# A change to a kernel

A Trainium2 kernel in raw Bass. Each change is traced through the code before it is run; then its result is given, and at the end why.

## The inputs

From the reference program:

~~~python
D_MODEL = 1024
BATCH = 1
SEQ = 1024
DEPTH = 2
CTX_LEN = 256
GRID_W = 64
Q_BLOCK = 128
ROPE_BASE = 10000.0
EPS = 1e-6
GQA_HEADS = 8
GQA_KV_HEADS = 2
GQA_HEAD_DIM = 64
MLA_HEADS = 8
MLA_Q_RANK = 256
MLA_KV_RANK = 128
MLA_NOPE_DIM = 64
MLA_ROPE_DIM = 32
MLA_V_DIM = 64
ATTN_WIDTH = GQA_HEADS * GQA_HEAD_DIM + MLA_HEADS * MLA_V_DIM
ATTN_SPLITS = (GQA_HEADS * GQA_HEAD_DIM, GQA_KV_HEADS * GQA_HEAD_DIM, GQA_KV_HEADS * GQA_HEAD_DIM,
               MLA_Q_RANK, MLA_KV_RANK, MLA_ROPE_DIM, ATTN_WIDTH)
ATTN_IN = (GQA_HEADS + 2 * GQA_KV_HEADS) * GQA_HEAD_DIM + MLA_Q_RANK + MLA_KV_RANK + MLA_ROPE_DIM + ATTN_WIDTH
HY_WIDTH = D_MODEL
HY_ORDER = 2
HY_SHORT = 3
HY_BANDS = 16
HY_EMB = 1 + 2 * HY_BANDS
HY_FFN = 64
HY_FAST_DECAY = 0.3
HY_SLOW_DECAY = 1.5
HY_DECAY_TARGET = 1e-2
CONV_CH = D_MODEL // 2
CONV_WIDTH = 31
SB_HEADS = 8
SB_HEAD_DIM = 64
SB_WIDTH = SB_HEADS * SB_HEAD_DIM
EV_IN = 2 * CONV_CH + 3 * SB_WIDTH
EV_OUT_IN = CONV_CH + SB_WIDTH
def setup_inputs(seed=0):
    out = dict(first_inputs(seed))
    for name, value in second_inputs(seed + 1).items():
        if name != "x":
            out[name + "_2"] = value
    return out
def setup_inputs(seed=0):
    import zlib
    import numpy as np
    out = dict(_drawn_inputs(seed))
    spreads = {}
    factors = {'attn_q_norm': 5.718,
     'attn_k_norm': 7.489,
     'mla_q_norm': 6.615,
     'hy_conv_b': 17.534,
     'hy_freq': 4.135,
     'ev_dw_b_2': 3.386,
     'ev_ln_b_2': 4.556,
     'ev_q_g_2': 3.668,
     'ev_k_g_2': 5.114,
     'od_rg_b_2': 25.375,
     'od_ig_b_2': 8.0,
     'hy_ffn_b2': 3.209}
    for name, (base, spread) in spreads.items():
        noise = np.random.default_rng([zlib.crc32(name.encode()), seed]).standard_normal(out[name].shape)
        drawn = base * np.exp(spread * noise) if base else spread * noise
        out[name] = __import__('jax').numpy.asarray(drawn.astype(out[name].dtype))
    for name, factor in factors.items():
        out[name] = (out[name] * factor).astype(out[name].dtype)
    return out
~~~

## The kernel

This version passes the check below. Parts that the changes do not touch are left out, as marked.

~~~python
from contextlib import ExitStack
import math
import numpy as np
import concourse.bass as bass
from concourse import mybir
F32 = mybir.dt.float32
I32 = mybir.dt.int32
ALU = mybir.AluOpType
ACT = mybir.ActivationFunctionType
AX = mybir.AxisListType
P = 128
D = 1024
KT = D // P
L = 1024
TT = L // P
NC = 512
CTX = 256
EPS = 1e-6
GQ, GKV, HD = 8, 2, 64
MH, MQR, MKR = 8, 256, 128
NOPE, ROPE = 64, 32
QD = NOPE + ROPE
# ... lines 23 to 29 left out
KEYS = CTX + L
# ... lines 31 to 35 left out
def signals(n):
    return n + START
def tools(nc, ctx, tag):
    used, fresh = [], []
    def sb(name, shape, dt=F32):
        return ctx.enter_context(nc.sbuf_tensor(f"{tag}_{name}", shape, dt))
    def pb(name, shape, dt=F32):
        return ctx.enter_context(nc.psum_tensor(f"{tag}_{name}", shape, dt))
    def sem(name, software=False):
        if software:
            fresh.append(nc.alloc_semaphore(f"{tag}_{name}"))
            return fresh[-1]
        used.append(ctx.enter_context(nc.semaphore(f"{tag}_{name}")))
        return used[-1]
# ... lines 50 to 74 left out
    def __init__(self, eng, sem, start=0):
        self.eng, self.sem, self.start, self.n = eng, sem, start, 0
# ... lines 77 to 82 left out
        sb, pb, sem, begin = tools(nc, ctx, "const")
# ... lines 84 to 91 left out
def stage_modulations(nc, d, svec):
    S, Q = 2, MODS_AT_ONCE
    per = 3 * D // NC
    groups = 2 * per // Q
    with ExitStack() as ctx:
        sb, pb, sem, begin = tools(nc, ctx, "mod")
# ... lines 98 to 105 left out
        with nc.Block() as block:
            @block.sync
            def _(sp):
# ... lines 109 to 111 left out
                for g in range(groups):
# ... lines 113 to 116 left out
                    for j in range(Q):
                        layer, c = divmod(g * Q + j, per)
                        cols = slice(c * NC, (c + 1) * NC)
# ... lines 120 to 125 left out
            def _(act):
# ... lines 127 to 130 left out
                for g in range(groups):
                    s = g % S
                    act.wait_ge(summed, signals(g + 1))
                    for j in range(Q):
                        at = (g * Q + j) * NC
# ... lines 136 to 158 left out
    for kt in range(KT):
# ... lines 160 to 163 left out
def norm_transpose(nc, tag, ident, src, shift, scale, norm_w, hT):
    SL = 4
    with ExitStack() as ctx:
        sb, pb, sem, begin = tools(nc, ctx, tag)
# ... lines 168 to 170 left out
        cols = sb("cols", [P, 3, KT])
# ... lines 172 to 181 left out
        turned, out_act, out_dve = sem("turned"), sem("out_act"), sem("out_dve")
# ... lines 183 to 263 left out
def attention_project(nc, tag, d, ident, src, n_tiles, key0, vec, with_queries):
    S = 2
    HK, HMQ, HMK = GQ, GQ + GKV, GQ + GKV + MH
# ... lines 267 to 274 left out
    NCH, NU = len(chunks), len(ups)
# ... lines 276 to 278 left out
    h0 = 0 if with_queries else HK
    e0 = HMQ if with_queries else HMK
    q_stores, kv_stores = 3, 3
    with ExitStack() as ctx:
        sb, pb, sem, begin = tools(nc, ctx, tag)
# ... lines 284 to 288 left out
        cols, gain = sb("cols", [P, 3, KT]), sb("gain", [P, KT])
# ... lines 290 to 297 left out
        low, lowT = sb("low", [P, MQR + MKR]), sb("lowT", [P, 3, P])
# ... lines 299 to 303 left out
        turn = pb("turn", [P, 2, 4, P])
# ... lines 305 to 313 left out
        sqd, meand, rstd, normed, turned = (sem(n) for n in ("sqd", "meand", "rstd", "normed", "turned"))
# ... lines 315 to 326 left out
        def before(n, s):
            return (n, 0) if s else (n - 1, 1)
# ... lines 329 to 341 left out
        with nc.Block() as block:
            @block.sync
            def _(sp):
                def load_x(n, s):
                    sp.wait_ge(normed, signals(n * S + (s + 1)))
                    at = bass.ds(n * (S * P) + s * P, P) if not isinstance(n, int) else slice((n * S + s) * P, (n * S + s + 1) * P)
                    sp.dma_start(x[:, s, :], src[at, :]).then_inc(x_in[s], 16)
                def load_rope(n, s):
                    sp.wait_ge(heads_ready, signals(n * S + (s + 1)))
                    a = n * (S * P) + (s * P + key0)
                    at = bass.ds(a, P) if not isinstance(n, int) else slice(a, a + P)
                    sp.dma_start(rope_a[:, s, :, :], d["k_rope_a"][at, :, :]).then_inc(rope_in[s], 16)
                    sp.dma_start(rope_m[:, s, :, :], d["k_rope_m"][at, :, :]).then_inc(rope_in[s], 16)
                def store(n, s):
# ... lines 356 to 358 left out
                    keys = bass.ds(a + key0, P) if not isinstance(n, int) else slice(a + key0, a + key0 + P)
# ... lines 360 to 375 left out
                for dst, v, count in ((w_head[:, 0:GQ, :], "attn_q_norm", GQ), (w_head[:, GQ:, :], "attn_k_norm", GKV)):
                    sp.dma_start(dst, row(d[v][0], P).unsqueeze(1).to_broadcast([P, count, HD])).then_inc(cols_in, 16)
# ... lines 378 to 400 left out
            def _(pool):
                nc.gpsimd.memset(eps[:, :], EPS).then_inc(consts, 1)
                nc.gpsimd.memset(neg_half[:, :], -0.5).then_inc(consts, 1)
                nc.gpsimd.memset(inv_n[:, 0:GQ + GKV], 1.0 / HD).then_inc(consts, 1)
# ... lines 405 to 414 left out
                def back(n, s):
                    t = n * S + s
                    pool.wait_ge(head_ms, signals(t + 1))
                    nc.gpsimd.tensor_tensor(hms[:, :], hms[:, :], eps[:, :], ALU.add).then_inc(head_added, 1)
                    pool.wait_ge(head_added, signals(t + 1))
                    nc.gpsimd.tensor_tensor(hr[:, :], hms[:, :], neg_half[:, :], ALU.pow).then_inc(head_r, 1)
# ... lines 421 to 427 left out
            def _(act):
# ... lines 429 to 439 left out
                def project(n, s, c):
# ... lines 441 to 447 left out
                    part = acc[:, (s * NCH + c) % 2, 0:b - a]
                    if a < C_GATE:
                        nc.scalar.activation(proj[:, s, a:b], part, ACT.Copy).then_inc(copied, 1)
                    else:
                        nc.scalar.activation(gate[:, s, a - C_GATE:b - C_GATE], part, ACT.Silu).then_inc(copied, 1)
                def expand(n, s):
# ... lines 454 to 457 left out
                    for u, (kind, a, b) in enumerate(ups):
                        act.wait_ge(expanded, signals(t * NU + (u + 1)))
                        part = up[:, u % 2, 0:b - a]
                        if kind == "q":
                            nc.scalar.activation(flat[:, HMQ * QD + a:HMQ * QD + b], part, ACT.Copy,
                                                 scale=QD ** -0.5).then_inc(up_copied, 1)
                        else:
# ... lines 465 to 467 left out
                            nc.scalar.activation(values[:, s, GKV + h:GKV + h + m, :], both[:, :, NOPE:],
                                                 ACT.Copy).then_inc(up_copied, 1)
                def empty(n, s, g):
                    if g == 1 and with_queries:
                        act.wait_ge(q_out[s], signals(n * (16 * q_stores)))
                    act.wait_ge(h_turned, signals((n * S + s) * NG + (g + 1)))
                    m = len(groups[g - 1])
                    nc.scalar.activation(headsT[:, s, 4 * (g - 1):4 * (g - 1) + m, :], hturn[0:QD, 1, 0:m, :],
                                         ACT.Copy).then_inc(h_emptied[1], 1)
# ... lines 477 to 499 left out
            def _(dve):
                LINKS = 16
                dve.sem_inc(normed, S)
                dve.sem_inc(heads_ready, S)
# ... lines 504 to 521 left out
                def back(n, s):
# ... lines 523 to 537 left out
                    nc.vector.tensor_tensor(hms[:, h0:12], hss[:, h0:12], inv_n[:, h0:12], ALU.mult).then_inc(head_ms, 1)
# ... lines 539 to 575 left out
                def empty(n, s):
                    t = n * S + s
                    if with_queries:
                        dve.wait_ge(q_out[s], signals(n * (16 * q_stores)))
                    for g in range(2, NG, 2):
                        dve.wait_ge(h_turned, signals(t * NG + (g + 1)))
                        m = len(groups[g - 1])
                        nc.vector.tensor_copy(headsT[:, s, 4 * (g - 1):4 * (g - 1) + m, :],
                                              hturn[0:QD, 0, 0:m, :]).then_inc(h_emptied[0], 1)
# ... lines 585 to 587 left out
                def step(n, s, prev, next):
# ... lines 589 to 592 left out
                    if prev:
                        empty(*before(n, s))
                    if next:
                        modulate(*after(n, s))
                def finish(n, s):
                    back(n, s)
                    empty(n, s)
                schedule(dve, prepare, step, finish)
            @block.tensor
            def _(pe):
                def turn_tokens(n, s):
                    t = n * S + s
                    pe.wait_ge(normed, signals(t + (S + 1)))
                    for half, emptied in enumerate((hT_act, hT_dve)):
                        pe.wait_ge(emptied, signals(t))
                        for j in range(4):
                            kt = half * 4 + j
                            last = nc.tensor.transpose(turn[:, half, j, :], xn[:, kt * P:(kt + 1) * P], ident[:, :])
# ... lines 611 to 623 left out
                def turn_low(n, s):
# ... lines 625 to 627 left out
                    for j in range(3):
                        last = nc.tensor.transpose(hturn[:, 0, j, :], low[:, j * P:(j + 1) * P], ident[:, :])
                    last.then_inc(h_turned, 1)
                def expand(n, s):
# ... lines 632 to 634 left out
                    for u, (kind, a, b) in enumerate(ups):
# ... lines 636 to 643 left out
                def turn_heads(n, s, g):
# ... lines 645 to 648 left out
                    for j, h in enumerate(groups[g - 1]):
                        last = nc.tensor.transpose(hturn[0:QD, g % 2, j, :], heads[:, h, :], ident[:, :])
                    last.then_inc(h_turned, 1)
                def heads_part(n, s, c):
                    for part in after_chunk[c]:
                        if part == "low":
                            turn_low(n, s)
                        elif part == "expand":
                            expand(n, s)
                        else:
                            turn_heads(n, s, part)
                def step(n, s, prev, next):
                    for c in range(NCH):
                        project(n, s, c)
                        if prev and c in after_chunk:
                            heads_part(*before(n, s), c)
                        if next and c == NCH - 2:
                            turn_tokens(*after(n, s))
                def finish(n, s):
                    for c in after_chunk:
                        heads_part(n, s, c)
                pe.sem_inc(copied, 2)
                pe.sem_inc(up_copied, 2)
                schedule(pe, turn_tokens, step, finish)
def stage_attention_project(nc, d, ident):
    attention_project(nc, "ctx", d, ident, d["ctx"][0], CTX // P, 0, 1, False)
    attention_project(nc, "lat", d, ident, d["x"][0], L // P, CTX, 0, True)
def stage_attention(nc, d, ident):
    KTL = KEYS // P
# ... lines 678 to 705 stand in the diff
                with eng.Fori(0, seg[3]) as i:
                    body(i + n0, i, seg)
                n0 += seg[3]
        NPAIRS = sum(seg[3] for seg in SEGMENTS)
        begin()
        with nc.Block() as block:
            @block.sync
            def _(sp):
# ... lines 714 to 724 stand in the diff
            @block.gpsimd
            def _(pool):
                def body(n, i, seg):
                    for s in range(2):
                        pool.wait_ge(o_done, signals(n * PAIR + (s + 1) * TT))
                        cols = bass.ds(i * (2 * HD) + (seg[0] + s) * HD, HD)
                        pool.dma_start(d["o0"][:, cols].rearrange("(t p) e -> p t e", p=P), o[:, s, :, :])\
                            .then_inc(stored[s], 16)
                    for s in range(2):
                        pool.wait_ge(stored[s], n * 16 + 16)
                        pool.sem_inc(o_free[s], 1)
                pairs(pool, body)
            def bodies(eng, body):
                with eng.Fori(0, NPAIRS - 1) as n:
                    body(n, True)
                body(NPAIRS - 1, False)
            @block.scalar
# ... lines 742 to 763 stand in the diff
            def _(dve):
                def maximum(n, j):
                    dve.wait_ge(scored, signals(n * PAIR + (j + 1)))
                    nc.vector.tensor_reduce(nmax[:, j % 2:j % 2 + 1], scores[:, j % 2, 0:KEYS], AX.X, ALU.max,
# ... lines 768 to 843 stand in the diff
    front(0, 0)
    with eng.Fori(0, n_tiles // 2 - 1) as i:
        front(i, 1)
        back(i, 0)
        front(i + 1, 0)
        back(i, 1)
    front(n_tiles // 2 - 1, 1)
    back(n_tiles // 2 - 1, 0)
    back(n_tiles // 2 - 1, 1)
def project_out(nc, tag, ident, src, gate, w, gain, resid, dst, final_w=None):
    S = 2
    planes = len(src.shape) == 3
    with ExitStack() as ctx:
        sb, pb, sem, begin = tools(nc, ctx, tag)
        weights = sb("weights", [P, KT, D])
        a, g, x = sb("a", [P, S, D]), sb("g", [P, S, D]), sb("x", [P, S, D])
        aT = sb("aT", [P, S, KT, P])
        y = sb("y", [P, S, D])
        gain_row, final_row = sb("gain_row", [P, D]), sb("final_row", [P, D])
        junk, ss, r = sb("junk", [P, D]), sb("ss", [P, S]), sb("r", [P, S])
        eps, neg_half = sb("eps", [P, 1]), sb("neg_half", [P, 1])
        turn = pb("turn", [P, 2, 4, P])
        acc = pb("acc", [P, 2, NC])
        w_in = [sem(f"w_in{c}") for c in range(2)]
# ... lines 868 to 870 left out
        gated, turned, aT_act, aT_dve, product, scaled, summed, done, sqd, added, rstd = (
            sem(n) for n in ("gated", "turned", "aT_act", "aT_dve", "product", "scaled", "summed", "done", "sqd",
                             "added", "rstd"))
        a_loads = 2 if gate is not None else 1
        begin()
        with nc.Block() as block:
            @block.sync
            def _(sp):
                def load_a(n, s):
# ... lines 880 to 885 left out
                    if gate is not None:
# ... lines 887 to 890 left out
                def store(n, s):
                    if final_w is not None:
# ... lines 893 to 903 left out
                if final_w is not None:
                    sp.dma_start(final_row[:, :], row(final_w, P)).then_inc(rows_in, 16)
                with sp.Fori(0, TT // S - 1) as i:
# ... lines 907 to 915 left out
            def _(pool):
# ... lines 917 to 919 left out
                if final_w is not None:
                    with pool.Fori(0, TT // S) as i:
# ... lines 922 to 927 left out
            def _(act):
                def front(n, s):
# ... lines 930 to 932 left out
                    nc.scalar.activation(aT[:, s, 0:4, :], turn[:, 0, :, :], ACT.Copy).then_inc(aT_act, 1)
                def back(n, s):
                    t = n * S + s
                    if final_w is not None:
                        act.wait_ge(summed, signals(t + (S + 1)))
                        nc.scalar.activation(junk[:, :], y[:, s, :], ACT.Square, scale=D ** -0.5,
                                             accum_out=ss[:, s:s + 1]).then_inc(sqd, 1)
                two_halves(act, TT, front, back)
            @block.vector
            def _(dve):
                dve.sem_inc(summed, S)
                dve.sem_inc(scaled, 2)
# ... lines 945 to 948 left out
                def front(n, s):
# ... lines 950 to 952 left out
                    nc.vector.tensor_copy(aT[:, s, 4:KT, :], turn[:, 1, :, :]).then_inc(aT_dve, 1)
                def back(n, s):
                    t = n * S + s
                    dve.wait_ge(rows_in, signals(16 if final_w is None else 32))
                    dve.wait_ge(stored[s], signals(n * 16))
                    for c in range(2):
                        half = slice(c * NC, (c + 1) * NC)
                        dve.wait_ge(product, signals(t * 2 + (2 * S + c + 1)))
                        nc.vector.tensor_tensor(y[:, s, half], acc[:, c, :], gain_row[:, half], ALU.mult).then_inc(scaled, 1)
# ... lines 962 to 980 left out
            def _(pe):
                pe.sem_inc(product, 2 * S)
                pe.sem_inc(turned, 2 * S)
                def front(n, s):
# ... lines 985 to 990 left out
                    for half, emptied in enumerate((aT_act, aT_dve)):
                        pe.wait_ge(emptied, signals(t))
# ... lines 993 to 996 left out
                def back(n, s):
                    t = n * S + s
                    pe.wait_ge(aT_act, signals(t + 1))
                    pe.wait_ge(aT_dve, signals(t + 1))
                    for c in range(2):
                        pe.wait_ge(w_in[c], signals(16))
                        pe.wait_ge(scaled, signals(t * 2 + (c + 1)))
                        for kt in range(KT):
                            mm = nc.tensor.matmul(acc[:, c, :], aT[:, s, kt, :], weights[:, kt, c * NC:(c + 1) * NC],
                                                  start=(kt == 0), stop=(kt == KT - 1))
                        mm.then_inc(product, 1)
                two_halves(pe, TT, front, back)
HY_PARTS = 3
HY_FFN, HY_BANDS = 64, 16
HY_EMB = 1 + 2 * HY_BANDS
PH = 4
CCH = 256
PASSES = 2 * D // CCH
MT = L // PH // P
TILES = PH * MT
QP = D // CCH
TAPS = 3
def stage_hyena_project(nc, d, ident, hT, svec):
    CH_TILES = D // P
    with ExitStack() as ctx:
        sb, pb, sem, begin = tools(nc, ctx, "hyp")
# ... lines 1023 to 1027 left out
        Q, MOD_GROUPS = MODS_AT_ONCE, 2 * HY_PARTS
        m_weights, m_bias, m_rows = sb("m_weights", [P, KT, Q * NC]), sb("m_bias", [P, NC]), sb("m_rows", [P, NC])
        acc = pb("acc", [P, 2, L])
        turn = pb("turn", [P, 2, 4, P])
# ... lines 1032 to 1035 left out
        taps_in, product, centred, sides, conved, turned, uT_act, uT_dve = (
            sem(n) for n in ("taps_in", "product", "centred", "sides", "conved", "turned", "uT_act", "uT_dve"))
# ... lines 1038 to 1044 left out
        with nc.Block() as block:
            @block.sync
            def _(sp):
# ... lines 1048 to 1051 left out
                def load(i, s):
                    sp.wait_ge(product, signals(i * CH_TILES + (s + 1) * HALF_TILES))
                    sp.dma_start(weights[:, s, :, :], wv[:, :, bass.ds(i * D + s * NC, NC)]).then_inc(w_in[s], 16)
# ... lines 1055 to 1071 left out
            def _(pool):
                per = 6 * D // (Q * NC)
                for g in range(MOD_GROUPS):
                    layer, at = g // per, g % per * Q * NC
                    pool.wait_ge(m_product, signals(g))
                    wv2 = d["mod_w_2"][layer].rearrange("(p kt) n -> p kt n", kt=KT)
                    pool.dma_start(m_weights[:, :, :], wv2[:, :, at:at + Q * NC]).then_inc(m_in, 16)
                    if g:
# ... lines 1080 to 1084 left out
                        pool.sem_inc(m_free, 1)
                    for j in range(Q):
                        cols = slice(at + j * NC, at + (j + 1) * NC)
                        pool.dma_start(m_bias[32 * j:32 * (j + 1), :], row(d["mod_b_2"][layer, cols], 32)).then_inc(m_in, 16)
# ... lines 1089 to 1100 left out
            def _(act):
                def centre(i, m):
# ... lines 1103 to 1106 left out
                    nc.scalar.activation(u[:, s, :], acc[:, s, :], ACT.Identity, bias=bias[:, bass.ds(q, 1)],
                                         scale=taps[:, 1, bass.ds(q, 1)]).then_inc(centred, 1)
                def empty(i, m):
                    q = i * CH_TILES + m
                    s = m % 2
                    act.wait_ge(turned, signals(q * 2 + 1))
                    act.wait_ge(part_out[s], signals(i * (16 * HALF_TILES) + 16 * (m // 2)))
                    nc.scalar.activation(uT[:, s, 0:4, :], turn[:, 0, :, :], ACT.Copy).then_inc(uT_act, 1)
# ... lines 1115 to 1125 left out
            def _(dve):
# ... lines 1127 to 1135 left out
                def empty(i, m):
                    q = i * CH_TILES + m
                    s = m % 2
                    dve.wait_ge(turned, signals(q * 2 + 2))
                    dve.wait_ge(part_out[s], signals(i * (16 * HALF_TILES) + 16 * (m // 2)))
                    nc.vector.tensor_copy(uT[:, s, 4:TT, :], turn[:, 1, :, :]).then_inc(uT_dve, 1)
# ... lines 1142 to 1199 left out
def stage_filter_hidden(nc, d):
# ... lines 1201 to 1203 left out
    with ExitStack() as ctx:
        sb, pb, sem, begin = tools(nc, ctx, "hid")
        emb, hidden = sb("emb", [HY_EMB, L]), sb("hidden", [HY_FFN, 2, L])
        w1, w2 = sb("w1", [HY_EMB, HY_FFN]), sb("w2", [HY_FFN, HY_FFN])
        cols = sb("cols", [HY_FFN, 3])
        arg, turns = sb("arg", [HY_FFN, L]), sb("turns", [HY_FFN, L])
# ... lines 1210 to 1252 left out
def stage_long_conv(nc, d):
    with ExitStack() as ctx:
        sb, pb, sem, begin = tools(nc, ctx, "lc")
        fwd = sb("fwd", [P, MT, PH + 1, 2, MT * P])
        inv = sb("inv", [P, MT, PH, 2, MT * P])
# ... lines 1258 to 1264 left out
        first = sb("first", [1, CCH])
        total, rnorm = sb("total", [P, TILES, CCH]), sb("rnorm", [P, CCH])
        u, uskip, part = sb("u", [P, TILES, CCH]), sb("uskip", [P, TILES, CCH]), sb("part", [P, TILES, CCH])
# ... lines 1268 to 1305 left out
        def turn(engine, even_sum, odd_sum, even_diff, odd_diff, out, way):
# ... lines 1307 to 1314 left out
        with nc.Block() as block:
            @block.sync
            def _(sp):
# ... lines 1318 to 1334 left out
                def body(i, more, ahead):
                    if more:
                        load_u(i + 1)
                    sp.wait_ge(conv_done, signals(i * PH + PH))
                    sp.dma_start(tokens(i + QP), tiled(part)).then_inc(z_out, 16)
                    sp.wait_ge(z_out, signals(i * 16 + 16))
                    if more:
                        sp.dma_start(tiled(part), tokens(i + (QP + 1))).then_inc(part_in, 16)
                passes(sp, lambda: None, body)
            @block.tensor
            def _(pe):
# ... lines 1346 to 1371 left out
                def k_parts(b, cs):
                    def at(r, v):
# ... lines 1374 to 1394 left out
                def body(i, more, ahead):
# ... lines 1396 to 1416 left out
            def _(act):
# ... lines 1418 to 1446 left out
                def body(i, more, ahead):
# ... lines 1448 to 1464 left out
            def _(dve):
# ... lines 1466 to 1497 left out
                def body(i, more, ahead):
# ... lines 1499 to 1528 left out
            def _(pool):
# ... lines 1530 to 1561 left out
                def body(i, more, ahead):
# ... lines 1563 to 1584 left out
def stage_even_project(nc, d, ident, hT):
# ... lines 1586 to 1588 left out
    with ExitStack() as ctx:
        sb, pb, sem, begin = tools(nc, ctx, "evp")
# ... lines 1591 to 1604 left out
        turn = acc[:, 4:6, :].rearrange("p b (c n) -> p b c n", n=P)
# ... lines 1606 to 1825 left out
        sb, pb, sem, begin = tools(nc, ctx, "sba")
        qT, kT = sb("qT", [P, L]), sb("kT", [P, L])
        v = sb("v", [P, TT, SBW])
        stay, take = sb("stay", [P, 2, L]), sb("take", [P, 2, L])
# ... lines 1830 to 1832 left out
        causal, after = sb("causal", [P, P]), sb("after", [P, P])
        o = sb("o", [P, TT, P])
        scores = pb("scores", [P, 2, L])
        turn = pb("turn", [P, 2, 4, P])
        out = pb("out", [P, 2, NC])
        v_in, masks_in, consts = sem("v_in"), sem("masks_in"), sem("consts")
        head_in, stored = ([sem(f"{n}{h}") for h in range(2)] for n in ("head_in", "stored"))
        scored, sig_stay, sig_take, stay_masked, masked, scanned, weighed = (
            sem(n) for n in ("scored", "sig_stay", "sig_take", "stay_masked", "masked", "scanned", "weighed"))
        turned, weighted, o_done = sem("turned"), sem("weighted"), sem("o_done")
        emptied = [sem(f"emptied{b}") for b in range(2)]
# ... lines 1844 to 1895 left out
            def bodies(eng, body):
                with eng.Fori(0, PAIRS - 1) as n:
                    body(n, True)
                body(PAIRS - 1, False)
# ... lines 1900 to 1907 left out
                def empty(n, j):
                    for g, (k, m) in enumerate(groups(j)):
                        if place(j, g) % 2 == 1:
                            act.wait_ge(turned, signals(n * NG + (place(j, g) + 1)))
                            act.wait_ge(weighted, signals(earlier(n, j, 2)))
                            nc.scalar.activation(weightT[:, j % 2, k:k + m, :], turn[:, 1, 0:m, :], ACT.Copy)\
                                .then_inc(emptied[1], 1)
                def body(n, more):
                    for j in range(STEPS):
                        empty(n, j)
                        if j + 2 < STEPS or more:
                            sigmoids(n, j + 2)
# ... lines 1920 to 1924 left out
                def weigh(n, j):
                    s, e = j % 2, (j % TT + 1) * P
                    dve.wait_ge(masked, signals(n * STEPS + (j + 1)))
                    nc.vector.tensor_tensor_scan(left[:, s, L - e:L][:, ::-1], stay[:, s, L - e:][:, ::-1], zeros[:, 0:e],
                                                 1.0, ALU.mult, ALU.add).then_inc(scanned, 1)
                    dve.wait_ge(scanned, signals(n * STEPS + (j + 1)))
                    dve.wait_ge(turned, signals(n * NG + (place(j - 2, len(groups(j - 2)) - 1) + 1 if j >= 2 else 0)))
                    nc.vector.tensor_tensor(weight[:, s, L - e:], take[:, s, L - e:], left[:, s, L - e + 1:], ALU.mult)\
                        .then_inc(weighed, 1)
                def empty(n, j):
                    for g, (k, m) in enumerate(groups(j)):
                        if place(j, g) % 2 == 0:
                            dve.wait_ge(turned, signals(n * NG + (place(j, g) + 1)))
                            dve.wait_ge(weighted, signals(earlier(n, j, 2)))
                            nc.vector.tensor_copy(weightT[:, j % 2, k:k + m, :], turn[:, 0, 0:m, :]).then_inc(emptied[0], 1)
# ... lines 1940 to 1945 left out
                def body(n, more):
                    for j in range(STEPS):
                        empty(n, j)
                        if j + 1 < STEPS or more:
                            weigh(n, j + 1)
                        if j:
                            take_out(n, j - 1)
                    take_out(n, STEPS - 1)
# ... lines 1954 to 1988 left out
                def body(n, more):
                    for j in range(STEPS):
                        turn_weights(n, j)
                        if j + 2 < STEPS or more:
                            score(n, j + 2)
                        if j:
                            multiply(n, j - 1)
                    multiply(n, STEPS - 1)
# ... lines 1997 to 2001 left out
LRU_W = 4
LRU_C = 8.0
def stage_recurrence(nc, d, ident, hT, gain, resid, dst):
    SL = 4
# ... lines 2006 to 2008 left out
        sb, pb, sem, begin = tools(nc, ctx, "lru")
# ... lines 2010 to 2012 left out
        taps, cols = sb("taps", [P, LRU_W, KT]), sb("cols", [P, 4, KT])
# ... lines 2014 to 2020 left out
        px, py, pr, pi = (pb(n, [P, 2, NC]) for n in ("px", "py", "pr", "pi"))
# ... lines 2022 to 2102 left out
                def back(i, m):
                    q = i * SL + m
                    pe.wait_ge(conved, signals(q + 1))
                    pe.wait_ge(i_ready, signals(q))
                    for v, bank in enumerate((pr, pi)):
                        for c in range(2):
                            mm = nc.tensor.matmul(bank[:, c, :], gate_w[:, m, v, :], xc[:, m % 2, c * NC:(c + 1) * NC],
                                                  start=True, stop=True)
                    mm.then_inc(gates_made, 1)
# ... lines 2112 to 2218 left out
EXPERTS = GROUPS * PER_GROUP
# ... lines 2220 to 2225 left out
MAX_PER = L // MB
WSLOTS = 3
PARTS = 3
def moe_route(nc, d, tag, ident, layer, src, vecs, dest, gate, tokens, block_parts, block_slot, load_expert, load_after):
    S = 4
    with ExitStack() as ctx:
        sb, pb, sem, begin = tools(nc, ctx, tag)
# ... lines 2233 to 2238 left out
        iota, earlier = sb("iota", [P, P]), sb("earlier", [P, P])
        steps128, ones, token = sb("steps128", [P, MAX_PER]), sb("ones", [P, P]), sb("token", [P, TT])
        GE = [P, TT, GROUPS, PER_GROUP]
        scores, biased = sb("scores", GE), sb("biased", GE)
        hi, lo = sb("hi", [P, TT, GROUPS, 2]), sb("lo", [P, TT, GROUPS, 2])
        top, second, low2 = (sb(n, [P, TT, GROUPS]) for n in ("top", "second", "low2"))
        best, index = sb("best", [P, TT]), sb("index", [P, TT])
# ... lines 2246 to 2252 left out
        more = sb("more", [P, EXPERTS, MAX_PER])
# ... lines 2254 to 2264 left out
        turn = pb("turn", [P, 2, 4, P])
# ... lines 2266 to 2271 left out
        turned, hT_act, hT_dve, scored, sigmoid = (sem(n) for n in ("turned", "hT_act", "hT_dve", "scored", "sigmoid"))
# ... lines 2273 to 2332 left out
                def back(n, s):
                    t = n * S + s
                    act.wait_ge(turned, signals(t * 2 + (2 * S + 1)))
                    act.wait_ge(scored, signals(t + 1))
                    nc.scalar.activation(hT[:, s, 0:4, :], turn[:, 0, :, :], ACT.Copy).then_inc(hT_act, 1)
# ... lines 2338 to 2352 left out
                def back(n, s):
                    t = n * S + s
                    pe.wait_ge(hT_act, signals(t + 1))
                    pe.wait_ge(hT_dve, signals(t + 1))
                    for kt in range(KT):
                        mm = nc.tensor.matmul(logits[:, bass.ds(t, 1), :].rearrange("p a e -> p (a e)"), hT[:, s, kt, :],
                                              router[:, kt, :], start=(kt == 0), stop=(kt == KT - 1))
                    mm.then_inc(scored, 1)
# ... lines 2361 to 2386 left out
                def back(n, s):
                    t = n * S + s
                    dve.wait_ge(turned, signals(t * 2 + (2 * S + 2)))
                    dve.wait_ge(scored, signals(t + 1))
                    nc.vector.tensor_copy(hT[:, s, 4:KT, :], turn[:, 1, :, :]).then_inc(hT_dve, 1)
# ... lines 2392 to 2499 left out
    S = 2
    with ExitStack() as ctx:
        sb, pb, sem, begin = tools(nc, ctx, tag)
# ... lines 2503 to 2509 left out
        turn = pb("turn", [P, 2, 4, P])
# ... lines 2511 to 2516 left out
        parts_in, token_ready, asked, turned, xT_act, xT_dve = (
            sem(n) for n in ("parts_in", "token_ready", "asked", "turned", "xT_act", "xT_dve"))
# ... lines 2519 to 2529 left out
        def before(n, s):
            return (n, 0) if s else (n - 1, 1)
# ... lines 2532 to 2713 left out
    S = 4
    with ExitStack() as ctx:
        sb, pb, sem, begin = tools(nc, ctx, tag)
# ... lines 2717 to 2719 left out
        gain_in, weighted, steps, summed = sem("gain_in"), sem("weighted"), sem("steps"), sem("summed")
# ... lines 2721 to 2770 left out
    at = 6 * D * (layer + 1)
    sh2, sc2, g2 = (mods[at + n * D:at + (n + 1) * D] for n in (3, 4, 5))
    with ExitStack() as ctx:
        sb, _, _, _ = tools(nc, ctx, f"moe{layer}")
# ... lines 2775 to 2784 left out
    rows, cols = np.arange(L) // grid, np.arange(L) % grid
# ... lines 2786 to 2805 left out
    inv = waves.reshape(MT * P, PH, 2, MT, P).transpose(4, 3, 1, 2, 0) / L
# ... lines 2807 to 2833 left out
        ident = ctx.enter_context(nc.sbuf_tensor("ident", [P, P], F32))
# ... lines 2835 to 2869 left out
~~~

## The check

Each version is built for the chip and then run in the instruction-level simulator with its race detector on. The run must end, and the outputs must be finite and agree with the reference within bounds. A version can fail by a data race, a semaphore race, a deadlock, NaN or inf, wrong values, a read of memory that it has not written, or a refusal by the build. The simulator fills memory that was never written with NaN and refuses most reads of bytes that still belong to an earlier tile.

## Change 1, to the kernel above

~~~diff
--- before.py
+++ after.py
@@ -678,28 +678,37 @@
     KGROUPS = [(0, 4), (4, 4), (8, KTL - 8)]
     NGR = len(KGROUPS)
     PAIR = 2 * TT
+    COUPLES = PAIR // 2
+    SPARE = slice(KEYS, KEYS + 2 * P)
     SEGMENTS = [(0, 0, 0, 2), (4, 1, 0, 2), (GQ, GKV, 1, 4)]
+    SHARED = GQ // 2
+    LOADS = 5
     with ExitStack() as ctx:
         sb, pb, sem, begin = tools(nc, ctx, "att")
-        qT, kT = sb("qT", [QD, 2, L]), sb("kT", [QD, 2, KEYS])
+        qT, kT = sb("qT", [P, 2, L]), sb("kT", [P, 2, KEYS])
         v = sb("v", [P, 2, KTL, HD])
-        probs, probsT = sb("probs", [P, 2, KEYS]), sb("probsT", [P, 2, KTL, P])
-        nmax, total, inv = sb("nmax", [P, 2]), sb("total", [P, 2]), sb("inv", [P, 2])
+        probs, probsT = sb("probs", [P, 2, KEYS]), sb("probsT", [P, 2, KTL, 2 * P])
+        nmax, total, inv = sb("nmax", [P, 2]), sb("total", [P, 2]), sb("inv", [P, 4])
+        oT, stack = sb("oT", [P, 2, 2 * P]), sb("stack", [P, HD])
         o = sb("o", [P, 2, TT, HD])
         scores = pb("scores", [P, 2, 3 * NC])
         turn = pb("turn", [P, 2, 4, P])
-        out = [scores[:, (j + 1) % 2, KEYS:KEYS + HD] for j in range(PAIR - 1)] + [turn[:, 0, 0, 0:HD]]
         head_in = [sem(f"head_in{s}") for s in range(2)]
-        scored, maxed, expd, turned = sem("scored"), sem("maxed"), sem("expd"), sem("turned")
-        emptied = [sem(f"emptied{b}") for b in range(2)]
-        weighted, inverted, o_done = sem("weighted"), sem("inverted"), sem("o_done")
+        scored, maxed, expd, turned, stacked = sem("scored"), sem("maxed"), sem("expd"), sem("turned"), sem("stacked")
+        pT_act, pT_dve = sem("pT_act"), sem("pT_dve")
+        weighted, oT_out, backed, inverted, o_done = (sem(n) for n in ("weighted", "oT_out", "backed", "inverted", "o_done"))
         o_free = [sem(f"o_free{s}") for s in range(2)]
         stored = [sem(f"stored{s}", software=True) for s in range(2)]
-        def bank(j, g):
-            return (j * NGR + g) % 2
-        def before(j, g):
-            return sum(bank(a, c) == bank(j, g) for a in range(PAIR) for c in range(NGR) if (a, c) < (j, g))
-        PER_BANK = PAIR * NGR // 2
+        TURNS = []
+        for j in range(PAIR):
+            TURNS += [("probs", j, 0), ("probs", j, 1)]
+            if j % 2 and j >= 3:
+                TURNS.append(("back", (j - 3) // 2, 0))
+            TURNS.append(("probs", j, 2))
+        TURNS.append(("back", COUPLES - 1, 0))
+        assert len(TURNS) % 2 == 0
+        def bank(what, j, g=0):
+            return TURNS.index((what, j, g)) % 2
         def pairs(eng, body):
             n0 = 0
             for seg in SEGMENTS:
@@ -714,11 +723,20 @@
                 def body(n, i, seg):
                     h0, k0, kstep, _ = seg
                     for s in range(2):
-                        sp.wait_ge(weighted, signals(n * PAIR + (s + 1) * TT))
+                        sp.wait_ge(weighted, signals(n * COUPLES + (s + 1) * (COUPLES // 2)))
                         kv = bass.ds(i * 2 + (k0 + s), 1) if kstep else slice(k0, k0 + 1)
-                        sp.dma_start(qT[:, s, :], d["QT"][bass.ds(i * 2 + (h0 + s), 1), :, :]
-                                     .rearrange("a e t -> (a e) t")).then_inc(head_in[s], 16)
-                        sp.dma_start(kT[:, s, :], d["KT"][kv, :, :].rearrange("a e t -> (a e) t")).then_inc(head_in[s], 16)
+                        head = bass.ds(i * 2 + (h0 + s), 1)
+                        if kstep:
+                            for e in (slice(0, HD), slice(HD, QD)):
+                                sp.dma_start(qT[e, s, :], d["QT"][head, e, :].rearrange("a e t -> (a e) t")).then_inc(head_in[s], 16)
+                                sp.dma_start(kT[e, s, :], d["KT"][kv, e, :].rearrange("a e t -> (a e) t")).then_inc(head_in[s], 16)
+                        else:
+                            for half, keys in enumerate((slice(0, KEYS), slice(NC, 2 * NC))):
+                                e = slice(half * HD, (half + 1) * HD)
+                                sp.dma_start(qT[e, s, :], d["QT"][head, 0:HD, :].rearrange("a e t -> (a e) t"))\
+                                    .then_inc(head_in[s], 16)
+                                sp.dma_start(kT[e, s, keys], d["KT"][kv, 0:HD, keys].rearrange("a e t -> (a e) t"))\
+                                    .then_inc(head_in[s], 16)
                         sp.dma_start(v[:, s, :, :], d["V"][kv, :, :].rearrange("a (kt p) e -> p (a kt) e", p=P))\
                             .then_inc(head_in[s], 16)
                 pairs(sp, body)
@@ -742,22 +760,30 @@
             def _(act):
                 def exp(n, j):
                     act.wait_ge(maxed, signals(n * PAIR + (j + 1)))
+                    if not (isinstance(n, int) and n == 0 and j == 0):
+                        act.wait_ge(turned, signals(n * (PAIR * NGR) + NGR * (j - 1)))
                     nc.scalar.activation(probs[:, j % 2, :], scores[:, j % 2, 0:KEYS], ACT.Exp,
                                          bias=nmax[:, j % 2:j % 2 + 1], accum_out=total[:, j % 2:j % 2 + 1])\
                         .then_inc(expd, 1)
                 def body(n, more):
-                    def empty(j, gs):
-                        for g in gs:
+                    def empty(j):
+                        c, u = j // 2, j % 2
+                        act.wait_ge(weighted, signals(n * COUPLES + (COUPLES + max(c - 1, 0))))
+                        for g in range(2):
                             k, m = KGROUPS[g]
-                            if bank(j, g) == 1:
-                                act.wait_ge(turned, signals(n * (PAIR * NGR) + (j * NGR + g + 1)))
-                                nc.scalar.activation(probsT[:, j % 2, k:k + m, :], turn[:, 1, 0:m, :], ACT.Copy)\
-                                    .then_inc(emptied[1], 1)
+                            act.wait_ge(turned, signals(n * (PAIR * NGR) + (j * NGR + g + 1)))
+                            nc.scalar.activation(probsT[:, c % 2, k:k + m, u * P:(u + 1) * P], turn[:, bank("probs", j, g), 0:m, :],
+                                                 ACT.Copy).then_inc(pT_act, 1)
                     for j in range(PAIR):
-                        empty(j, range(NGR - 1))
-                        if j + 1 < PAIR or more:
-                            exp(n, j + 1)
-                        empty(j, [NGR - 1])
+                        following = j + 1 < PAIR or more
+                        if j % 2 == 0:
+                            if following:
+                                exp(n, j + 1)
+                            empty(j)
+                        else:
+                            empty(j)
+                            if following:
+                                exp(n, j + 1)
                 exp(0, 0)
                 bodies(act, body)
             @block.vector
@@ -768,76 +794,130 @@
                                             negate=True).then_inc(maxed, 1)
                 def body(n, more):
                     def empty(j):
-                        for g, (k, m) in enumerate(KGROUPS):
-                            if bank(j, g) == 0:
-                                dve.wait_ge(turned, signals(n * (PAIR * NGR) + (j * NGR + g + 1)))
-                                nc.vector.tensor_copy(probsT[:, j % 2, k:k + m, :], turn[:, 0, 0:m, :])\
-                                    .then_inc(emptied[0], 1)
+                        c, u = j // 2, j % 2
+                        k, m = KGROUPS[2]
+                        dve.wait_ge(turned, signals(n * (PAIR * NGR) + (j * NGR + NGR)))
+                        dve.wait_ge(weighted, signals(n * COUPLES + (COUPLES + max(c - 1, 0))))
+                        nc.vector.tensor_copy(probsT[:, c % 2, k:k + m, u * P:(u + 1) * P], turn[:, bank("probs", j, 2), 0:m, :])\
+                            .then_inc(pT_dve, 1)
                     def invert(j):
                         dve.wait_ge(expd, signals(n * PAIR + (j + 1)))
-                        dve.wait_ge(o_done, signals(n * PAIR + max(j - 1, 0)))
-                        nc.vector.reciprocal(inv[:, j % 2:j % 2 + 1], total[:, j % 2:j % 2 + 1]).then_inc(inverted, 1)
-                    def normalise(j):
-                        s, b = j // TT, j % 2
-                        dve.wait_ge(inverted, signals(n * PAIR + (j + 1)))
-                        dve.wait_ge(weighted, signals(n * PAIR + (PAIR + j + 1)))
-                        if j % TT == 0:
+                        dve.wait_ge(o_done, signals(n * PAIR + max(j - 3, 0)))
+                        nc.vector.reciprocal(inv[:, j % 4:j % 4 + 1], total[:, j % 2:j % 2 + 1]).then_inc(inverted, 1)
+                    def take(c):
+                        dve.wait_ge(weighted, signals(n * COUPLES + (COUPLES + c + 1)))
+                        dve.wait_ge(backed, signals(n * COUPLES + max(c - 1, 0)))
+                        nc.vector.tensor_copy(oT[:, c % 2, :], scores[:, 0, SPARE]).then_inc(oT_out, 1)
+                    def normalise(c):
+                        s = 2 * c // TT
+                        dve.wait_ge(inverted, signals(n * PAIR + (2 * c + 2)))
+                        dve.wait_ge(backed, signals(n * COUPLES + (c + 1)))
+                        if 2 * c % TT == 0:
                             dve.wait_ge(o_free[s], signals(n))
-                        nc.vector.tensor_scalar(o[:, s, j % TT, :], out[j], inv[:, b:b + 1], None, ALU.mult)\
-                            .then_inc(o_done, 1)
+                        for u in range(2):
+                            j = 2 * c + u
+                            nc.vector.tensor_scalar(o[:, s, j % TT, :], turn[:, bank("back", c), 0, u * HD:(u + 1) * HD],
+                                                    inv[:, j % 4:j % 4 + 1], None, ALU.mult).then_inc(o_done, 1)
                     for j in range(PAIR):
-                        empty(j)
                         invert(j)
-                        if j:
-                            normalise(j - 1)
+                        if j % 2 == 0 and j:
+                            take(j // 2 - 1)
+                        if j % 2 and j >= 3:
+                            normalise((j - 3) // 2)
                         if j + 2 < PAIR or more:
-                            maximum(n, j + 2)
-                    normalise(PAIR - 1)
+                            if j % 2 == 0:
+                                maximum(n, j + 2)
+                                empty(j)
+                            else:
+                                empty(j)
+                                maximum(n, j + 2)
+                        else:
+                            empty(j)
+                    take(COUPLES - 1)
+                    normalise(COUPLES - 1)
+                nc.vector.tensor_tensor(stack[:, :], ident[:, 0:HD], ident[:, HD:], ALU.add).then_inc(stacked, 1)
                 maximum(0, 0)
                 maximum(0, 1)
                 bodies(dve, body)
             @block.tensor
             def _(pe):
-                def score(n, j, chunk):
-                    s, t = j // TT % 2, j % TT
-                    if t == 0 and chunk == 0:
-                        pe.wait_ge(head_in[s], signals(n * 48 + 48 * (1 + j // PAIR)))
-                    if chunk == 0 and not (isinstance(n, int) and n == 0 and j < 2):
+                def score(n, j, shared):
+                    s, t, b = j // TT % 2, j % TT, j % 2
+                    cols = slice(t * P, (t + 1) * P)
+                    first = isinstance(n, int) and n == 0 and j < 2
+                    if t == 0:
+                        pe.wait_ge(head_in[s], signals(n * (16 * LOADS) + 16 * LOADS * (1 + j // PAIR)))
+                    if not first:
                         pe.wait_ge(expd, signals(n * PAIR + (j - 1)))
-                    a, b = chunk * NC, min(chunk * NC + NC, KEYS)
-                    mm = nc.tensor.matmul(scores[:, j % 2, a:b], qT[:, s, t * P:(t + 1) * P], kT[:, s, a:b],
-                                          start=True, stop=True)
-                    if b == KEYS:
-                        mm.then_inc(scored, 1)
-                def body(n, more):
-                    def weigh(j):
-                        for g in range(1, NGR):
-                            pe.wait_ge(emptied[bank(j, g)], signals(n * PER_BANK + (before(j, g) + 1)))
+                    low, high = (slice(0, HD), slice(HD, 2 * HD)) if shared else (slice(0, QD), slice(0, QD))
+                    def part(e, a, z):
+                        return nc.tensor.matmul(scores[:, b, a:z], qT[e, s, cols], kT[e, s, a:z], start=True, stop=True)
+                    part(low, 0, NC)
+                    part(high, NC, 2 * NC)
+                    if not first and b == 0:
+                        pe.wait_ge(oT_out, signals(n * COUPLES + (j - 2) // 2))
+                    part(low, 2 * NC, KEYS).then_inc(scored, 1)
+                def body(n, shared, following):
+                    def emptied(what, j, g=0):
+                        at = TURNS.index((what, j, g)) - 2
+                        back, turns = (0, at) if at >= 0 else (1, at + len(TURNS))
+                        what, j, g = TURNS[turns]
+                        if what == "back":
+                            pe.wait_ge(o_done, signals(n * PAIR + (2 * j + 2 - back * PAIR)))
+                        elif g < 2:
+                            pe.wait_ge(pT_act, signals(n * (2 * PAIR) + (2 * j + g + 1 - back * 2 * PAIR)))
+                        else:
+                            pe.wait_ge(pT_dve, signals(n * PAIR + (j + 1 - back * PAIR)))
+                    def turn_probs(j, g):
+                        emptied("probs", j, g)
+                        k, m = KGROUPS[g]
+                        for a in range(m):
+                            last = nc.tensor.transpose(turn[:, bank("probs", j, g), a, :], probs[:, j % 2, (k + a) * P:(k + a + 1) * P],
+                                                       ident[:, :])
+                        last.then_inc(turned, 1)
+                    def weigh(c):
+                        pe.wait_ge(pT_act, signals(n * (2 * PAIR) + (4 * c + 4)))
+                        pe.wait_ge(pT_dve, signals(n * PAIR + (2 * c + 2)))
+                        pe.wait_ge(oT_out, signals(n * COUPLES + c))
                         for kt in range(KTL):
-                            mm = nc.tensor.matmul(out[j], probsT[:, j % 2, kt, :], v[:, j // TT, kt, :],
-                                                  start=(kt == 0), stop=(kt == KTL - 1))
+                            e = slice(kt % 2 * HD, (kt % 2 + 1) * HD)
+                            mm = nc.tensor.matmul(scores[e, 0, SPARE], v[:, 2 * c // TT, kt, :], probsT[:, c % 2, kt, :],
+                                                  start=(kt < 2), stop=(kt >= KTL - 2))
                         mm.then_inc(weighted, 1)
+                    def back(c):
+                        pe.wait_ge(oT_out, signals(n * COUPLES + (c + 1)))
+                        emptied("back", c)
+                        for u in range(2):
+                            mm = nc.tensor.matmul(turn[:, bank("back", c), 0, u * HD:(u + 1) * HD], oT[:, c % 2, u * P:(u + 1) * P],
+                                                  stack[:, :], start=True, stop=True)
+                        mm.then_inc(backed, 1)
                     for j in range(PAIR):
                         pe.wait_ge(expd, signals(n * PAIR + (j + 1)))
-                        if j == 0:
-                            pe.wait_ge(o_done, signals(n * PAIR))
-                        for g, (k, m) in enumerate(KGROUPS):
-                            b = bank(j, g)
-                            pe.wait_ge(emptied[b], signals(n * PER_BANK + before(j, g)))
-                            for a in range(m):
-                                last = nc.tensor.transpose(turn[:, b, a, :], probs[:, j % 2, (k + a) * P:(k + a + 1) * P],
-                                                           ident[:, :])
-                            last.then_inc(turned, 1)
-                            if j + 2 < PAIR or more:
-                                score(n, j + 2, g)
-                        if j:
-                            weigh(j - 1)
-                    weigh(PAIR - 1)
-                pe.sem_inc(weighted, PAIR)
+                        turn_probs(j, 0)
+                        turn_probs(j, 1)
+                        if j % 2 == 0 and j:
+                            weigh(j // 2 - 1)
+                        if j + 2 < PAIR:
+                            score(n, j + 2, shared)
+                        elif following is not None:
+                            score(n, j + 2, following)
+                        if j % 2 and j >= 3:
+                            back((j - 3) // 2)
+                        turn_probs(j, 2)
+                    if following is not None:
+                        pe.wait_ge(expd, signals(n * PAIR + (PAIR + 1)))
+                    weigh(COUPLES - 1)
+                    back(COUPLES - 1)
+                pe.sem_inc(weighted, COUPLES)
+                pe.wait_ge(stacked, signals(1))
                 for j in range(2):
-                    for chunk in range(NGR):
-                        score(0, j, chunk)
-                bodies(pe, body)
+                    score(0, j, True)
+                with pe.Fori(0, SHARED - 1) as n:
+                    body(n, True, True)
+                body(SHARED - 1, True, False)
+                with pe.Fori(SHARED, NPAIRS - 1) as n:
+                    body(n, False, False)
+                body(NPAIRS - 1, False, None)
 def rows_of(n, s, slots=2):
     return bass.ds(n * (slots * P) + s * P, P)
 def two_halves(eng, n_tiles, front, back):
~~~

### Trace

1. The diff, hunk by hunk.
- Constants: COUPLES = 8, SPARE = columns 1280:1536, SHARED = 4, LOADS = 5.
- Buffers: qT and kT grow to 128 partitions, probsT to 256 tokens per key tile, and inv to four slots. oT and stack are new. Semaphores stacked, pT_act, pT_dve, oT_out and backed replace the emptied pair.
- TURNS sets the alternation of the two `turn` banks.
- sync: five loads per head.
- scalar: exp gains a wait on turned; empty takes groups 0 and 1.
- vector: empty takes group 2; take and normalise work per couple.
- tensor: scores may be split by rows, weigh gives a transposed output in SPARE, back turns it, and the loop is split at pair 4.

2. Space and banks. KEYS = 1280, KTL = 10, NGR = 3, PAIR = 16. `scores` takes 2 x 1536 x 4 B = 12288 B, six banks; `turn` takes the other two. Slot 0's SPARE is the upper half of bank 2, whose lower half holds keys 1024:1280. probsT is 20 KiB per partition and every other buffer is at most 10 KiB, so SBUF is not near its limit.

3. Loads. Both branches issue 2 x 2 + 1 = 5 DMAs, so `16 * LOADS` = 80 per head. The shared branch writes rows 0:64 with all keys, and rows 64:128 with keys 512:1024. The matching reads are `part(low, 0, NC)`, `part(high, NC, 2 * NC)` and `part(low, 2 * NC, KEYS)`: keys 0:512 low, 512:1024 high, 1024:1280 low. All are written. MLA reads rows 0:96, loaded as 0:64 and 64:96. The slot reload at pair n, s=0 waits for 8n+4; with 8 pre-added, that means weigh(3) of pair n-1. It follows all slot-0 scores (j=0..7) on the PE. For s=1 it is weigh(7). Are the sliced views legal? `"a e t -> (a e) t"` merges a dim of size 1, whose stride does not matter to the addresses; the builder's treatment is not printed.

4. Segments. SEGMENTS sums to 2+2+4 = 8 pairs, and the first 4 are GQA. The PE runs n=0..2, 3, 4..6, 7. At n=3, `following` is False, so scores 16 and 17 of that pair use the 96-row form that its SP loads supply.

5. Row tiles. Could low and high parts meet in one bank? They write banks 0, 1 and 2 of the slot, all different. The Trainium skill's tensor engine page states that matmuls end in program order even when tiles overlap, so the increment on the third part covers all three.

6. weigh. lhsT is v [128,64], rhs is probsT [128,256], and output is 64 partitions by 256. Even kt goes to partitions 0:64, odd kt to 64:128. `start=(kt < 2)` starts each half once. The PSUM page states that the clear covers the bank times the quadrants written, so kt=1 clears quadrants 2 and 3 only and leaves kt=0's sums alone. Each half adds five tiles.

7. Does weigh in bank 2 collide with a reader of slot 0? At even j the PE has waited for exp(j), hence maximum(j) as well; score(j+2) is not yet issued. At the pair's end, score(16) already sits in slot 0, but `pe.wait_ge(expd, signals(n * PAIR + (PAIR + 1)))` covers exp(16). The third score part waits oT_out: for score(2) the value is 8n, for score(16) it is 8n+7, which is take(6). take(7) is covered by score(2) of the next pair. exp(j+2) needs maximum(j+2), issued on DVE after take. That bank is closed.

8. back. stack[p, q] is 1 where q = p mod 64, so oT.T @ stack adds both halves and gives tokens on partitions. u=1's start clears bits only; u=0's data stays and nothing accumulates. stack is written once and the PE waits stacked.

9. turn banks. TURNS has 48 + 8 = 56 entries. PE order at j=3 is p(3,0), p(3,1), score, back(0), p(3,2), as in the list. Entry 0 looks back to entry 54 = p(15,2), waiting pT_dve 16n; entry 1 looks to 55 = back(7), waiting o_done 16n. back(0) is entry 11, needing entry 9 = p(3,0): pT_act 32n+7, and 2*3+0+1 = 7. The name `back` inside emptied is a local integer, and that function does not call back.

10. SBUF reuse.
- probs: exp(j) waits turned 48n+3(j-1), all turns through j-2.
- probsT: c=0 and c=1 wait for all earlier pairs' weighs; c=3 waits for two, so weigh(1) has ended.
- oT: take(c) waits backed 8n+c-1, so back(c-2) has read the slot.
- inv: invert(4) waits o_done 16n+1; normalise(0) ran at j=3. invert(15) needs 12, and normalise(5) gives 12.
- total: invert(j) precedes maximum(j+2) on DVE's FIFO, and exp(j+2) waits for that maximum.

11. Deadlock, first trips. j=0: p(0,2) needs ACT's first empty; ACT first runs exp(1), whose maximum precedes the loop. Then p(1,0) needs p(0,1) emptied and p(1,1) needs DVE empty(0), reached after maximum(2), whose score(2) precedes p(0,2).

12. Middle. j=7: p(7,0) needs ACT empty(6), p(7,1) DVE empty(6), back(2) needs take(2) from DVE step 6 and ACT empty(7) group 0. ACT does that empty before exp(8). DVE's normalise(2) then passes, empty(7) follows p(7,2), then maximum(9). At j=8, p(8,0) needs normalise(2), which is done. weigh(3) needs pT_act 16 and pT_dve 8, both reached. score(10) needs take(3), which DVE does right after invert(8). ACT's exp(9) needs turned 3*8, through p(7,2), and precedes empty(8), which releases p(8,2). No cycle.

13. Last. After p(15,2), exp(16) needs maximum(16), done at DVE step 14. weigh(7) then releases take(7), placed after maximum(17), whose score came at PE j=15. back(7) waits back(6)'s normalise, value 16n+14. In pair 7 no exp(16) is issued and `following` None skips the wait. Consistent.

14. Output. normalise(c) waits `backed` c+1 and at c=0 and c=4 o_free[s]. o_done rises by 16 per pair, so the pool's values 8 and 16 still mark each head.

15. Weighing. No fault appears in the printed lines. The riskiest access is weigh(7) writing bank 2 while the next pair's scores sit there, closed by the extra expd wait. What stays open is builder acceptance of the sliced rearranges and the non-zero Fori start. The forecast is a pass.

Verdict before the run: it passes the check (chance of passing: 82 in 100).

### Result

The version passed the check.

## Why change 1 passed

A near version failed with a data race:

~~~text
PsumBankConflict: PSUM bank conflict (core 0): PE WRITE(att_scores) and the earlier PE WRITE(att_scores) both use PSUM bank 1, partitions 0-31, and nothing orders them: the earlier instruction is PE instruction #840 and engine PE is only synchronized with PE instructions through #838. PSUM collision: two Tensor Engine matmuls from different row tiles (stationary operands at SBUF partitions 64 and 0, tiling mode 64x128) write the same PSUM bank quadrant (partitions 0-127 and 0-127) without ordering. The PE array runs different row tiles of one tiling mode concurrently; on trn2 this is NRT error 1004 (PSUM_COLLISION) at 4 or more fp32 columns per matmul and silently wrong sums at 1-2 columns.
[cut]
~~~

From that version to this one (the hunks that bear on the fault; 4 others are left out):

~~~diff
--- before.py
+++ after.py
@@ -680,5 +680,4 @@
     PAIR = 2 * TT
     COUPLES = PAIR // 2
-    HALF_K = KEYS // 2
     SPARE = slice(KEYS, KEYS + 2 * P)
     SEGMENTS = [(0, 0, 0, 2), (4, 1, 0, 2), (GQ, GKV, 1, 4)]
@@ -732,9 +732,9 @@
                                 sp.dma_start(kT[e, s, :], d["KT"][kv, e, :].rearrange("a e t -> (a e) t")).then_inc(head_in[s], 16)
                         else:
-                            for half in range(2):
-                                e, keys = slice(half * HD, (half + 1) * HD), slice(half * HALF_K, (half + 1) * HALF_K)
+                            for half, keys in enumerate((slice(0, KEYS), slice(NC, 2 * NC))):
+                                e = slice(half * HD, (half + 1) * HD)
                                 sp.dma_start(qT[e, s, :], d["QT"][head, 0:HD, :].rearrange("a e t -> (a e) t"))\
                                     .then_inc(head_in[s], 16)
-                                sp.dma_start(kT[e, s, 0:HALF_K], d["KT"][kv, 0:HD, keys].rearrange("a e t -> (a e) t"))\
+                                sp.dma_start(kT[e, s, keys], d["KT"][kv, 0:HD, keys].rearrange("a e t -> (a e) t"))\
                                     .then_inc(head_in[s], 16)
                         sp.dma_start(v[:, s, :, :], d["V"][kv, :, :].rearrange("a (kt p) e -> p (a kt) e", p=P))\
@@ -850,22 +850,12 @@
                     if not first:
                         pe.wait_ge(expd, signals(n * PAIR + (j - 1)))
-                    low, high = slice(0, HD), slice(HD, 2 * HD)
-                    def part(e, a, z, offset):
-                        return nc.tensor.matmul(scores[:, b, a:z], qT[e, s, cols], kT[e, s, a - offset:z - offset],
-                                                start=True, stop=True)
-                    if shared:
-                        part(low, 0, NC, 0)
-                        part(high, HALF_K, 2 * NC, HALF_K)
-                    else:
-                        part(slice(0, QD), 0, NC, 0)
-                        part(slice(0, QD), NC, 2 * NC, 0)
+                    low, high = (slice(0, HD), slice(HD, 2 * HD)) if shared else (slice(0, QD), slice(0, QD))
+                    def part(e, a, z):
+                        return nc.tensor.matmul(scores[:, b, a:z], qT[e, s, cols], kT[e, s, a:z], start=True, stop=True)
+                    part(low, 0, NC)
+                    part(high, NC, 2 * NC)
                     if not first and b == 0:
                         pe.wait_ge(oT_out, signals(n * COUPLES + (j - 2) // 2))
-                    if shared:
-                        part(high, 2 * NC, KEYS, HALF_K)
-                        last = part(low, NC, HALF_K, 0)
-                    else:
-                        last = part(slice(0, QD), 2 * NC, KEYS, 0)
-                    last.then_inc(scored, 1)
+                    part(low, 2 * NC, KEYS).then_inc(scored, 1)
                 def body(n, shared, following):
                     def emptied(what, j, g=0):
~~~

The delicate place is the shared score, where two 64-row matmuls from partitions 0:64 and 64:128 can run in the array together. The deciding rule is in both the message and the PSUM page: different row tiles of one tiling mode must not write one bank quadrant unordered.

In this version the pieces meet on bank edges. `part(low, 0, NC)` fills bank 0 of the slot, `part(high, NC, 2 * NC)` bank 1 and `part(low, 2 * NC, KEYS)` bank 2, so the two row tiles never share a bank within a tile's score. The next score in that slot waits `expd`. The loads match: low rows hold all keys, high rows hold `slice(NC, 2 * NC)`.

The near version split the keys at `HALF_K`, 640. `part(high, HALF_K, 2 * NC, HALF_K)` wrote keys 640:1024 and `part(low, NC, HALF_K, 0)` wrote 512:640, both in bank 1 with no completion wait between them. The message reports bank 1 of `att_scores` with stationary operands at partitions 64 and 0, in mode 64x128. That fits this pair. Disjoint columns give no protection. The page measured error 1004 on trn2 for such writes at four or more fp32 columns, so that version would be at risk on a chip as well.

The trace in hindsight. The forecast was right. Step 5 decided it: it asked whether the low and high parts meet in a bank and found banks 0, 1 and 2, the property the near version lacked. Step 3 supplied the matching key ranges. The pass settles for the build the two doubts left open in step 15, the sliced rearranges and the Fori with a non-zero start. Both rested on builder behaviour that is not printed.

To carry over. When a score is split over row tiles of the array, list the PSUM bank of every piece and check that unordered pieces from different row tiles of one tiling mode never share a bank quadrant, even at disjoint columns. A cut that is not a multiple of 512 fp32 columns puts its two sides in one bank.
